# A change to a kernel

A Trainium2 kernel in raw Bass. Each change is traced through the code before it is run; then its result is given, and at the end why.

## The inputs

From the reference program:

~~~python
D_MODEL = 1024
BATCH = 1
SEQ = 256
DEPTH = 1
CTX_LEN = 256
GRID_W = 64
HEAD_DIM = 64
GQA_HEADS = 8
GQA_KV_HEADS = 2
GQA_GROUP = GQA_HEADS // GQA_KV_HEADS
DIFF_HEADS = 4
DIFF_V_DIM = 2 * HEAD_DIM
MIX_WIDTH = GQA_HEADS * HEAD_DIM + DIFF_HEADS * DIFF_V_DIM
A_Q_COLS = GQA_HEADS * HEAD_DIM
A_KV_COLS = GQA_KV_HEADS * HEAD_DIM
B_QK_COLS = DIFF_HEADS * 2 * HEAD_DIM
B_V_COLS = DIFF_HEADS * DIFF_V_DIM
QKV_COLS = A_Q_COLS + 2 * A_KV_COLS + 2 * B_QK_COLS + B_V_COLS
Q_BLOCK = 128
ROPE_THETA = 10000.0
N_EXPERTS = 32
TOP_K = 4
D_FF = D_MODEL
SWIGLU_ALPHA = 1.702
SWIGLU_LIMIT = 7.0
EXPERT_BLOCK = 128
N_MOD = 6
EPS = 1e-6
DEPTH_2 = 2
N_MIXERS = 2
N_RET = (DEPTH_2 + 1) // 2
N_S5 = DEPTH_2 // 2
RET_HEADS = 4
RET_DK = D_MODEL // RET_HEADS
RET_DV = 2 * RET_DK
RET_QK = RET_HEADS * RET_DK
RET_V = RET_HEADS * RET_DV
RET_PROJ = 2 * RET_QK + 2 * RET_V
RET_CHUNK = 128
ROPE_BASE = 10000.0
S5_GROUP = 16
S5_GROUPS = D_MODEL // S5_GROUP
S5_STATE = 64
def setup_inputs(seed=0):
    out = dict(first_inputs(seed))
    for name, value in second_inputs(seed + 1).items():
        if name != "x":
            out[name + "_2"] = value
    return out
def setup_inputs(seed=0):
    import zlib
    import numpy as np
    out = dict(_drawn_inputs(seed))
    spreads = {}
    factors = {'g_attn': 3.538,
     'gqa_q_norm': 8.0,
     'gqa_k_norm': 8.0,
     'b_router': 3.978,
     'b_in': 8.0,
     'b_out': 8.0,
     's5_lam_re_2': 64.0,
     's5_log_dt_2': 16.211,
     's5_b_re_2': 25.743,
     's5_b_im_2': 24.979,
     's5_c_re_2': 23.706,
     's5_c_im_2': 28.024,
     'ffn_conv_b_2': 5.172,
     'final_norm_g_2': 7.944,
     'diff_subln': 3.825,
     's5_lam_im_2': 5.839}
    for name, (base, spread) in spreads.items():
        noise = np.random.default_rng([zlib.crc32(name.encode()), seed]).standard_normal(out[name].shape)
        drawn = base * np.exp(spread * noise) if base else spread * noise
        out[name] = __import__('jax').numpy.asarray(drawn.astype(out[name].dtype))
    for name, factor in factors.items():
        out[name] = (out[name] * factor).astype(out[name].dtype)
    return out
~~~

## The kernel

This version passes the check below. Parts that the changes do not touch are left out, as marked.

~~~python
from contextlib import ExitStack
import numpy as np
import concourse.bass as bass
from concourse import mybir
F32 = mybir.dt.float32
I32 = mybir.dt.int32
U32 = mybir.dt.uint32
ALU = mybir.AluOpType
ACT = mybir.ActivationFunctionType
AX_X = mybir.AxisListType.X
P = 128
T = 256
TT = T // P
D = 1024
KD = D // P
# ... lines 16 to 21 left out
ATT_SCALE = HD ** -0.5
# ... lines 23 to 33 left out
RET_HEADS = 4
# ... lines 35 to 38 left out
GROUPS = 64
STATE = 64
GROUP = 16
S5_PAIRS = GROUPS // 2
LAG = 4
S5_CHUNKS = T // LAG
# ... lines 45 to 55 left out
BANK = 512
# ... lines 57 to 82 left out
def constants():
    c = np.zeros((P, N_CONST), np.float32)
    def put(name, a):
        at, width = CONST[name]
# ... lines 87 to 92 left out
    for d in range(P):
        first = d % 32 < 16
# ... lines 95 to 108 left out
    half = P
# ... lines 110 to 114 left out
    decay = np.zeros((P, RET_HEADS, 2, T))
# ... lines 116 to 122 left out
STEP_SLABS = [2, 1, 1, 1] * 4
MOD_KEYS = ([("ada", s) for s in range(12)] + [("ada2", 0, s) for s in range(12)]
# ... lines 125 to 131 stand in the diff
    assert next(keys, None) is None
    return steps
ATT_SLABS = attention_slabs()
# ... lines 135 to 153 stand in the diff
    uses = [0] * 4
    turn = {"among": (0, 1, 2, 3), "next": 0}
    def take_turns(*banks):
        turn.update(among=banks, next=0)
    def chunk(*keys):
        for k in keys:
            assert k not in chunks
            chunks[k] = len(chunks)
            b = turn["among"][turn["next"] % len(turn["among"])]
            bank[k], use[k] = b, uses[b]
            uses[b] += 1
            turn["next"] += 1
    def slab(key, n):
        for i in range(n):
            chunk((key, i))
        slabs[key] = len(chunks)
    chunk(("norm", 1), ("norm", 0))
    for key in MOD_KEYS[:4]:
# ... lines 172 to 184 left out
        for group in ended:
            chunk(("cols", group))
        for key in ATT_SLABS[t]:
# ... lines 188 to 193 left out
    slab("wo0", 2)
    slab("wo1", 2)
    chunk(("norm", 2), ("router", 0), ("htok", 0), ("htok", 1), ("htok", 2), ("htok", 3), ("pos", 0),
# ... lines 197 to 204 stand in the diff
        slab(("rv", s), 2)
    for s in range(4):
        slab(("rg", s), 2)
    for step in RET_STEPS:
# ... lines 209 to 226 stand in the diff
    chunk(("norm", 6))
    for s in range(2):
        slab(("s5in", s), 2)
# ... lines 230 to 247 left out
    for key in SLAB_KEYS[SLABS_1:]:
# ... lines 249 to 253 left out
        at, freed[key] = queue.pop(0)
# ... lines 255 to 260 left out
    def __init__(self, eng, sem, base=0):
        self.eng, self.sem, self.base, self.n = eng, sem, base, 0
    def mark(self, ins):
        ins.then_inc(self.sem, 1)
        self.n += 1
    def link(self, ins):
        self.mark(ins)
        self.eng.wait_ge(self.sem, self.base + self.n)
def transformer_blocks_kernel(nc, small, const, xT, cT, pos, w_ada, w_qkv, w_o, w_router, w_in,
# ... lines 270 to 272 left out
    with ctx:
        def sb(name, shape, dt=F32):
            return ctx.enter_context(nc.sbuf_tensor(name, shape, dt))
        def sem(name):
            return ctx.enter_context(nc.semaphore(name))
# ... lines 278 to 281 left out
        sq = sb("sq", [P, KD, T])
        rstd = sb("rstd", [P, 4, T])
        mod = sb("mod", [P, 48, 2])
        mod2 = sb("mod2", [P, 2, 48])
        aff = sb("aff", [P, 8, KD])
        tiny = sb("tiny", [P, 640])
# ... lines 288 to 292 left out
        def con(name, *dims):
            at, width = CONST[name]
            return consts[:, at:at + width]
# ... lines 296 to 298 left out
        def flat(ap):
            return ap.rearrange("p a b -> p (a b)")
# ... lines 301 to 322 left out
        rows = rope_t
# ... lines 324 to 342 left out
        bias = cut(2, 16)
# ... lines 344 to 362 left out
        h2 = cut(KD, T)
        after_h2 = cut.at
        rq = cut(8, T)
        rk = cut(8, T)
        rv = cut(TT, 2048)
        rg = cut(16, T)
        cos2 = cut(T)
        sin2 = cut(T)
# ... lines 371 to 377 stand in the diff
        after_val = cut.at
        conv = after_decay[:, 0:4 * T].rearrange("p (a b) -> p a b", b=2 * T)
# ... lines 380 to 401 left out
        assert HELD[1] == HELD[0] + 1 and HELD[3] == HELD[2] + 1
        s5_g = flat(ring[:, HELD[0]:HELD[0] + 2, :]).rearrange("p (u c n) -> p u c n", u=S5_PAIRS, c=2)
        s5_c_pow = flat(ring[:, HELD[2]:HELD[2] + 2, :]).rearrange("p (u c n) -> p u c n", u=S5_PAIRS, c=2)
# ... lines 405 to 410 stand in the diff
        in_frame = spare.rearrange("p (c u t) -> p c u t", c=2, t=S5_CHUNKS)
        scanned = after_decay[:, 0:1024].rearrange("p (c u t) -> p c u t", c=2, t=S5_CHUNKS)
        states = [state_0, state_1]
        decay_t = flat(sq[:]).rearrange("p (u t) -> p u t", t=S5_CHUNKS)
        d_eye = spare.rearrange("p (u n) -> p u n", n=32)
        s5 = tiny[:, 0:14 * S5_PAIRS].rearrange("p (a b) -> p a b", b=S5_PAIRS)
# ... lines 417 to 436 left out
        acc_ready = sem("acc_ready")
        acc_free = [sem(f"acc_free{b}") for b in range(4)]
        rows_used = sem("modulation_rows_used")
# ... lines 440 to 442 left out
        affine_ready = sem("affine_ready")
# ... lines 444 to 473 left out
        sin_ready = sem("sin_ready")
        ret_tanh = sem("ret_tanh")
# ... lines 476 to 482 stand in the diff
        rout_ready = sem("rout_ready")
        rout_added = sem("rout_added")
# ... lines 485 to 505 left out
        s5_decay = sem("s5_decay")
# ... lines 507 to 516 left out
        dve_step = sem("dve_step")
        act_step = sem("act_step")
        pool_step = sem("pool_step")
        class ExpertSems:
            def __init__(self):
# ... lines 522 to 535 left out
                self.step = sem("expert_step")
# ... lines 537 to 539 left out
        def cols(w, n0, n1):
            return w[:, n0:n1].rearrange("(k p) n -> p k n", p=P)
        def source(key):
            kind, s = (key, 0) if isinstance(key, str) else (key[0], key[-1])
# ... lines 544 to 572 left out
        def slab(key):
            return in_ring(SLOT[key], source(key))
        def bank(key):
            return psum[:, BANK_OF[key], :]
        def half(key, m):
            return psum[:, BANK_OF[key], T * m:T * m + T]
        def two(ap):
            return ap.rearrange("p (a b) -> p a b", a=2)
        def over_tiles(ap, n):
            return ap.unsqueeze(1).to_broadcast([P, n, ap.shape[-1]])
        def read_ready(eng, key):
            eng.wait_ge(acc_ready, CHUNK[key] + 1)
        def read_done(ins, key):
            ins.then_inc(acc_free[BANK_OF[key]], 1)
        def copied(eng, key):
            eng.wait_ge(acc_free[BANK_OF[key]], USE[key] + 1)
        EARLY_KEYS = [("rout", s) for s in range(EARLY_ROUT)]
        def slab_left(eng, key):
            if key in MOD_NUMBER:
                eng.wait_ge(rows_used, MOD_NUMBER[key] + 1)
# ... lines 593 to 627 left out
        }
        def squares(i, k):
# ... lines 630 to 638 stand in the diff
            at_decay = CONST["decay"][0]
            sp.dma_start(smalls[:, 0:SMALL_FIRST], small[:, 0:SMALL_FIRST]).then_inc(small_in, 16)
# ... lines 641 to 714 left out
        def _(pe):
# ... lines 716 to 726 left out
            def features(key, rhs, per_chunk, k_tiles=KD, m_tiles=4, first=None):
                arrived(key)
                w = slab(key)
                for m in range(m_tiles):
                    c = (key, m // per_chunk)
                    if m % per_chunk == 0:
                        begin(c)
                    width = BANK // per_chunk
                    for k in range(k_tiles):
                        if m == 0 and first:
                            first(k)
                        r = rhs(k)
                        n, at = r.shape[-1], (m % per_chunk) * width
                        ins = nc.tensor.matmul(bank(c)[:, at:at + n], w[:, k, m * P:m * P + P], r,
                                               start=(k == 0), stop=(k == k_tiles - 1))
                    if m % per_chunk == per_chunk - 1:
                        end(ins)
# ... lines 744 to 751 left out
            def norm(i):
# ... lines 753 to 755 left out
                    ins = nc.tensor.matmul(half(("norm", i), 0), con("ones"), sq[:, k, :],
                                           start=(k == 0), stop=(k == KD - 1))
                end(ins)
            def h_tiles(i):
                return lambda k: pe.wait_ge(h_ready, H_BASE[i] + k + 1)
            def modulation_rows(key):
                group, s = MOD_NUMBER[key] // 4, MOD_NUMBER[key] % 4
                b = ROWS_BANK[group]
                arrived(key)
                w = slab(key)
                for k in range(KD):
                    q = k % 4
                    at = cond32[:, k, 6 - 2 * s:38 - 2 * s] if key[0] == "ada" else cond32_2[:, k, 3 - s:35 - s]
                    ins = nc.tensor.matmul(psum[32 * q:32 * q + 32, b, :], at, w[:, k, :],
                                           start=(s == 0 and k < 4), stop=(s == 3 and k >= 4))
                ins.then_inc(rows_used, 1)
            def modulation_cols(group):
                key = ("cols", group)
                begin(key)
                pe.wait_ge(rows_copied, group + 1)
                for m in range(4):
                    ins = nc.tensor.matmul(bank(key)[:, 8 * m:8 * m + 8], rows_of(group)[:, m * P:m * P + P],
                                           con("pick"), start=True, stop=True)
                end(ins)
# ... lines 780 to 911 left out
                nc.tensor.matmul(psum[:, 4 + i, :], con("ones"), flat(sq[:, 2 * i:2 * i + 2, :]),
                                 start=True, stop=True).then_inc(onorm_ready, 1)
# ... lines 914 to 942 left out
            nc.tensor.matmul(b[:, 0:E], con("before"), mask[:, 0, :], start=True, stop=True)
            nc.tensor.matmul(b[:, E:2 * E], con("ones"), mask[:, 0, :], start=True, stop=False)
            nc.tensor.matmul(b[:, E:2 * E], con("before"), mask[:, 1, :], start=False, stop=True)
            nc.tensor.matmul(b[:, 2 * E:3 * E], con("ones"), mask[:, 0, :], start=True, stop=False)
            end(nc.tensor.matmul(b[:, 2 * E:3 * E], con("ones"), mask[:, 1, :], start=False, stop=True))
# ... lines 948 to 985 left out
            def experts(s, halves, i, full, ring_slot):
                width = CAP * halves
                def rows(j, act, k_tiles, n_slabs, banks, j0):
# ... lines 989 to 1052 left out
            for k in range(KD):
                pe.wait_ge(squares_ready, squares(3, k))
                nc.tensor.matmul(half(("norm", 3), 0), con("ones"), sq[:, k, :], start=(k == 0), stop=(k == KD - 1))
# ... lines 1056 to 1063 stand in the diff
                arrived(("rv", s))
                tokens(("rv", s), lambda k, t: h2[:, k, t * P:t * P + P], TT, BANK)
# ... lines 1066 to 1075 left out
            for step in RET_STEPS:
                kind, h = step[0], step[1]
                if kind == "rout":
                    pe.wait_ge(ret_done, RET_HEADS - 1)
                    arrived(step)
# ... lines 1081 to 1122 stand in the diff
            for s in range(EARLY_ROUT, 4):
                features(("rout", s), lambda k: rg[:, k, :], 2, k_tiles=16, m_tiles=2)
# ... lines 1125 to 1142 left out
            def sum_k():
                pe.wait_ge(s5_c_powers, 1)
                pe.wait_ge(s5_g_copied, 4)
                for j in range(8):
                    for c in range(2):
                        for q in range(4):
                            ins = nc.tensor.matmul(psum[32 * q:32 * q + 32, 4 + j // 4, P * (j % 4):P * (j % 4) + P],
                                                   b_block[:, c, 4 * j + q, :], s5_c_pow[:, 4 * j + q, c, :],
# ... lines 1151 to 1171 stand in the diff
                    pe.wait_ge(s5_k_copied, 1)
                else:
# ... lines 1174 to 1247 left out
        def _(act):
            own = Steps(act, act_step)
            def norm(i):
# ... lines 1251 to 1256 left out
                if i < 2:
                    nc.scalar.activation(sq[:], src[:], ACT.Square).then_inc(squares_ready, 1)
                    return
                for n in range(4):
# ... lines 1261 to 1264 left out
                    if i == 5 and n < EARLY_ROUT:
                        act.wait_ge(rout_added, n + 1)
# ... lines 1267 to 1270 left out
            def guesses(pairs, n, signal):
# ... lines 1272 to 1274 left out
                for out, _ in pairs:
                    nc.scalar.activation(out, out, ACT.Exp, scale=-0.5).then_inc(signal, 1)
            def guess(key, out, width, n, signal):
                read_ready(act, key)
                guesses([(out, bank(key)[:, 0:width])], n, signal)
# ... lines 1280 to 1282 left out
            def scale_and_shift(i):
# ... lines 1284 to 1291 left out
                act.wait_ge(affine_ready, AFFINE[i])
                for k in range(KD):
                    act.wait_ge(normed_ready, 4 * norm_turn(i) + k // 2 + 1)
                    nc.scalar.activation(out[:, k, :], out[:, k, :], ACT.Identity,
# ... lines 1296 to 1302 stand in the diff
            act.wait_ge(small_in, 16)
            for n, name in enumerate(("cond", "cond2")):
# ... lines 1305 to 1319 left out
            def copy(key, out, width=BANK, scale=1.0):
                read_ready(act, key)
                src = bank(key)[:, 0:width]
                if len(out.shape) == 3:
                    src = src.rearrange("p (a b) -> p a b", b=out.shape[2])
                read_done(nc.scalar.activation(out, src, ACT.Copy, scale=scale), key)
# ... lines 1326 to 1330 left out
            nc.scalar.activation(sq[:, 0:4, :], q_all[:, 0:4, :], ACT.Square).then_inc(qk_square, 1)
            nc.scalar.activation(flat(sq[:, 4:6, :]), k_all[:, 0, :], ACT.Square).then_inc(qk_square, 1)
# ... lines 1333 to 1341 left out
            def probabilities(u):
# ... lines 1343 to 1345 left out
                nc.scalar.activation(probs[:, u % 4, :], psum[:, 4 + u % 2, :], ACT.Exp,
                                     bias=soft[:, u, 0:1], scale=ATT_SCALE, accum_out=soft[:, u, 1:2]
                                     ).then_inc(probs_ready, 1)
            def copy_turned(t, a):
# ... lines 1350 to 1358 left out
                nc.scalar.activation(turned_at(t, a)[:, :, b * P:b * P + P], src, ACT.Copy).then_inc(pt_ready, 1)
# ... lines 1360 to 1392 left out
            def copy_bank(s, out, src, signal):
                nc.scalar.activation(out, src, ACT.Copy).then_inc(signal, 1)
# ... lines 1395 to 1423 left out
            norm(3)
            act.wait_ge(variance_ready, 1)
            own.link(nc.scalar.activation(flat(rstd[:, 0:2, :]), flat(rstd[:, 2:4, :]), ACT.Ln))
# ... lines 1427 to 1438 stand in the diff
                elif s == 1:
                    act.wait_ge(s5_dt, 2)
                    nc.scalar.activation(s5[:, 1, :], s5[:, 1, :], ACT.Exp).then_inc(s5_exp, 1)
                elif s == 2:
                    act.wait_ge(s5_angle, 1)
                    for n in range(2):
                        nc.scalar.activation(s5[:, 4 + n, :], s5[:, 2 + n, :], ACT.Sin).then_inc(s5_exp, 1)
            for s in range(4):
                for c in range(2):
# ... lines 1448 to 1454 left out
                    nc.scalar.activation(rot[:, n % 2, :], bank(key), ACT.Tanh, scale=0.5).then_inc(ret_tanh, 1)
            nc.scalar.preload_act_table_set(LN_AND_EXP)
            act.wait_ge(ret_gate, 8)
            for step in RET_STEPS:
                kind, h = step[0], step[1]
                if kind == "ada2":
                    for group in groups_ending([step]):
                        copy_rows(group)
# ... lines 1463 to 1477 stand in the diff
                    at = PART * part + 2 * n
                    ins = nc.scalar.activation(s5_g[:, at:at + 2].rearrange("p u c n -> p (u c n)"),
                                               psum[:, 4 + n, :], ACT.Copy)
                ins.then_inc(s5_g_copied, 1)
            def copy_k():
                act.wait_ge(s5_zeroed, 1)
                act.wait_ge(s5_k_summed, 1)
                for q in range(4):
                    src = flat(psum[32 * q:32 * q + 32, 4:6, :]).rearrange("p (j n) -> p j n", n=P)
                    for lag in range(LAG):
                        ins = nc.scalar.activation(s5_k[32 * lag:32 * lag + 32, q:S5_PAIRS:4, 32 * lag:P],
                                                   src[:, :, 0:P - 32 * lag], ACT.Copy)
                ins.then_inc(s5_k_copied, 1)
            def ffn(layer):
                norm(5 + 2 * layer)
                apply(5 + 2 * layer)
                if layer == 0:
                    act.wait_ge(s5_b_turned, 1)
# ... lines 1496 to 1501 stand in the diff
                    for c in range(2):
                        n = 2 * s + c
# ... lines 1504 to 1511 left out
                        for a in range(2):
                            k = 2 * m + a
                            ins = nc.scalar.activation(conv[:, m % 2, a * T:a * T + T], half(key, a), ACT.Identity,
                                                       scale=w[:, 2, k:k + 1], bias=b[:, k:k + 1])
# ... lines 1516 to 1521 left out
                if layer == 0:
                    for q in range(4):
                        for lag in range(LAG):
# ... lines 1525 to 1531 stand in the diff
                                     ).then_inc(conv_tanh, 1)
# ... lines 1533 to 1538 stand in the diff
                key = (("s5in", part // 2), part % 2)
                read_ready(act, key)
                src = two(bank(key)).rearrange("p m (t a) -> p m t a", a=LAG)
# ... lines 1542 to 1562 left out
            for part in range(S5_PARTS):
                act.wait_ge(s5_gelu_in, part + 1)
                nc.scalar.activation(y_of(part), y_of(part), ACT.Tanh, scale=GELU_C).then_inc(s5_gelu_t, 1)
# ... lines 1566 to 1584 left out
        def _(dve):
            own = Steps(dve, dve_step)
            V = nc.vector
            def refine(src, y, v, t, n, guess_sem, count):
                dve.wait_ge(guess_sem, count)
                own.link(V.tensor_scalar(v, src, -0.5 / n, -0.5 * EPS, ALU.mult, ALU.add))
                own.link(V.tensor_tensor(t, y, y, ALU.mult))
                own.link(V.tensor_tensor(t, t, v, ALU.mult))
                ins = V.scalar_tensor_tensor(out=y, in0=t, scalar=1.5, in1=y, op0=ALU.add, op1=ALU.mult)
                return ins
            def norm(i):
# ... lines 1596 to 1600 left out
                for n in range(4):
                    V.tensor_tensor(out[:, 2 * n:2 * n + 2, :], src[:, 2 * n:2 * n + 2, :],
                                    over_tiles(rstd[:, 0, :], 2), ALU.mult).then_inc(normed_ready, 1)
# ... lines 1604 to 1612 left out
            def modulation(group):
                key = ("cols", group)
                read_ready(dve, key)
                at = 16 * (group % 3)
                if group < 3:
                    src = bank(key)[:, 0:32].rearrange("p (m s c) -> p s m c", s=4, c=2)
                    out = mod[:, at:at + 16, :].rearrange("p (s m) c -> p s m c", m=4)
                    b = sml("b_ada")[:, at:at + 16].rearrange("p (s m) -> p s m", m=4)
                    ins = V.tensor_tensor(out, src, b.unsqueeze(3).to_broadcast([P, 4, 4, 2]), ALU.add)
                else:
                    layer = group // 3 - 1
                    src = bank(key)[:, 0:32].rearrange("p (m n) -> p n m", n=8)[:, 0:4, :]
                    out = mod2[:, layer, at:at + 16].rearrange("p (s m) -> p s m", m=4)
                    b = sml("b_ada2")[:, 48 * layer + at:48 * layer + at + 16].rearrange("p (s m) -> p s m", m=4)
                    ins = V.tensor_tensor(out, src, b, ALU.add)
                read_done(ins, key)
# ... lines 1629 to 1633 left out
            dve.wait_ge(dve_step, own.n)
            own.mark(V.scalar_tensor_tensor(out=aff[:, 0, :], in0=mod[:, 8:16, 1], scalar=1.0, in1=sml("g_attn"),
                                            op0=ALU.add, op1=ALU.mult))
            V.scalar_tensor_tensor(out=aff[:, 1, :], in0=mod[:, 8:16, 0], scalar=1.0, in1=sml("g_attn"),
                                   op0=ALU.add, op1=ALU.mult).then_inc(affine_ready, 1)
# ... lines 1639 to 1654 left out
            for n_done, i in enumerate(i for after in ROPES_AFTER for i in after):
# ... lines 1656 to 1667 left out
                dve.wait_ge(dve_step, own.n)
# ... lines 1669 to 1705 left out
            V.scalar_tensor_tensor(out=aff[:, 2, :], in0=mod[:, 32:40, 0], scalar=1.0, in1=sml("g_ffn"),
                                   op0=ALU.add, op1=ALU.mult).then_inc(affine_ready, 1)
# ... lines 1708 to 1710 left out
            V.tensor_scalar(aff[:, 4, :], mod2[:, 0, 32:40], 1.0, None, ALU.add).then_inc(affine_ready, 1)
# ... lines 1712 to 1732 left out
            def x_complete(keys):
                for key in keys:
                    copied(dve, key)
                V.memset(tiny[:, 499:500], 0.0).then_inc(x_ready, 1)
# ... lines 1737 to 1751 left out
            V.tensor_tensor(top_e[:, :, 0:TOP_K], top[:, :, 0:TOP_K],
                            top[:, :, 0:1].to_broadcast([P, TT, TOP_K]), ALU.subtract).then_inc(top_ready, 1)
# ... lines 1754 to 1800 left out
            def experts(s, halves, i, experts_of, b, next_experts, next_b):
                width = CAP * halves
                step = Steps(dve, s.step, i * 9)
# ... lines 1804 to 1813 left out
                dve.wait_ge(s.step, step.base + step.n)
# ... lines 1815 to 1839 left out
            def last_scattered(s, n):
# ... lines 1841 to 1845 left out
                dve.wait_ge(dve_step, own.n)
                for c in range(4):
# ... lines 1848 to 1857 left out
                    dve.wait_ge(dve_step, own.n)
                    dve.sem_inc(x_moe, 1)
            own.link(V.memset(y_slot, 0.0))
            own.link(V.memset(g_slot, 0.0))
            for c in range(2):
                dve.sem_inc(moe.x_free[c], 1)
            for c in range(2):
                dve.sem_inc(moe.y_copied, 1)
# ... lines 1866 to 1868 left out
            dve.wait_ge(dve_step, own.n)
            n_flags = (BLOCKS - 1) * E
            own.link(V.tensor_tensor_scan(out=cum, data0=con("ones")[:, 0:n_flags], data1=flat(flags), initial=0.0,
                                          op0=ALU.mult, op1=ALU.add))
# ... lines 1873 to 1893 left out
            V.memset(tiny[:, 499:500], 0.0).then_inc(x_ready, 1)
# ... lines 1895 to 1900 left out
            dve.wait_ge(dve_step, own.n)
# ... lines 1902 to 1907 left out
            for n in range(4):
                V.tensor_tensor(h2[:, 2 * n:2 * n + 2, :], x[:, 2 * n:2 * n + 2, :],
                                over_tiles(rstd[:, 1, :], 2), ALU.mult).then_inc(normed_ready, 1)
# ... lines 1911 to 1914 left out
            dve.wait_ge(dve_step, own.n)
# ... lines 1916 to 1927 left out
            reduce_angle(rk[:, 0, :], rk[:, 1, :], rot[:, 0, T:2 * T], rot[:, 0, 0:T]).then_inc(angle_ready, 1)
            dve.wait_ge(sin_ready, 2)
            for n, (name, dst) in enumerate((("rq", rq), ("rk", rk))):
                for h in range(RET_HEADS):
# ... lines 1932 to 1936 left out
                    dve.wait_ge(dve_step, own.n)
                    copied(dve, key)
                    own.mark(V.tensor_tensor(dst[:, 2 * h, :], a[:, 0, :], b[:, 1, :], ALU.subtract))
# ... lines 1940 to 1945 stand in the diff
            dve.wait_ge(s5_exp, 1)
            own.link(V.tensor_tensor(row(10), im, row(0), ALU.mult))
# ... lines 1948 to 1981 left out
            V.memset(tiny[:, 639:640], 0.0).then_inc(s5_ab, 1)
            for s in range(4):
                for c in range(2):
# ... lines 1985 to 1991 left out
                    copied(dve, key)
                    V.memset(tiny[:, 499:500], 0.0).then_inc(ret_gate, 1)
            dve.wait_ge(decay_in, 16)
# ... lines 1995 to 2033 stand in the diff
                    k = 2 * s + m
                    ins = V.scalar_tensor_tensor(out=x[:, k, :], in0=psum[:, 6 + s, T * m:T * m + T],
# ... lines 2036 to 2039 left out
                ins.then_inc(rout_added, 1)
# ... lines 2041 to 2043 left out
            dve.wait_ge(dve_step, own.n)
            dve.wait_ge(rout_added, EARLY_ROUT)
# ... lines 2046 to 2051 stand in the diff
                    key = (("up", layer, n // 2), n % 2)
                    dve.wait_ge(conv_start, 22 * layer + 2 * m + 2)
                    ps = two(bank(key))
                    cv = two(conv[:, m % 2, :])
                    for lag in (1, 2):
# ... lines 2057 to 2065 left out
                        if lag == 1:
                            dve.wait_ge(dve_step, own.n)
                    dve.wait_ge(dve_step, own.n)
                    copied(dve, key)
                    V.memset(tiny[:, 499:500], 0.0).then_inc(conv_ready, 1)
# ... lines 2071 to 2090 left out
            dve.wait_ge(s5_decay, 1)
# ... lines 2092 to 2096 left out
            def to_frame(part):
# ... lines 2098 to 2102 left out
                dve.wait_ge(dve_step, own.n)
# ... lines 2104 to 2109 left out
                dve.wait_ge(dve_step, own.n)
            def from_frame(part):
# ... lines 2112 to 2118 left out
                dve.sem_inc(s5_state, 1)
# ... lines 2120 to 2124 left out
            def gelu_out(part):
# ... lines 2126 to 2131 left out
                dve.sem_inc(s5_gelu, 1)
# ... lines 2133 to 2169 left out
            dve.wait_ge(dve_step, own.n)
# ... lines 2171 to 2174 left out
        def _(pool):
            own = Steps(pool, pool_step)
            G = nc.gpsimd
# ... lines 2178 to 2181 left out
            pool.dma_start(rot[:, 0, 0:T].bitcast(I32), pos).then_inc(pos_in, 16)
            pool.wait_ge(pos_in, 16)
            G.tensor_copy(rk[:, 0, :], rot[:, 0, 0:T].bitcast(I32)).then_inc(pos_ready, 1)
            read_ready(pool, ("ro", RET_HEADS - 1, 1))
            pool.wait_ge(ret_done, RET_HEADS)
# ... lines 2187 to 2202 left out
            def in_blocks(out, a, at):
                for c in range(2):
                    for g in range(2):
                        own.mark(G.tensor_scalar(out[:, c, :, at + GROUP * g:at + GROUP * g + GROUP], a[:, c],
                                                 con("state_mask")[:, g:g + 1], None, ALU.mult))
# ... lines 2208 to 2213 stand in the diff
                    times(b_power[:, 0], b_power[:, 1], b_turned[:, 0, of_half], b_turned[:, 1, of_half],
                          p_r[:, of_half], p_i[:, of_half], (ALU.subtract, ALU.add))
                    in_blocks(b_powers[n], b_power, 32 * lag)
                    pool.wait_ge(pool_step, own.n)
                G.memset(tiny[:, 638:639], 0.0).then_inc(s5_b_powers, 1)
# ... lines 2219 to 2223 left out
            for lag in range(LAG):
# ... lines 2225 to 2227 left out
                if lag == 0:
                    pool.wait_ge(s5_g_turned, 4)
                    G.memset(s5_k[:], 0.0).then_inc(s5_zeroed, 1)
# ... lines 2231 to 2263 left out
            G.memset(tab_t[:, 0:1], 0.0).then_inc(s5_table, 1)
# ... lines 2265 to 2268 left out
            G.memset(tiny[:, 638:639], 0.0).then_inc(s5_c_powers, 1)
            own.link(G.tensor_tensor(eye, con("fold")[:, 0:32], con("fold")[:, 32:64], ALU.add))
# ... lines 2271 to 2276 stand in the diff
                a = s5_k[rows_of_lag, :, 32 * lag:32 * lag + 32]
# ... lines 2278 to 2287 stand in the diff
    a = {k: np.asarray(v) for k, v in inputs.items()}
    def columns(v):
# ... lines 2290 to 2343 left out
~~~

## The check

Each version is built for the chip and then run in the instruction-level simulator with its race detector on. The run must end, and the outputs must be finite and agree with the reference within bounds. A version can fail by a data race, a semaphore race, a deadlock, NaN or inf, wrong values, a read of memory that it has not written, or a refusal by the build. The simulator fills memory that was never written with NaN and refuses most reads of bytes that still belong to an earlier tile.

## Change 1, to the kernel above

~~~diff
--- before.py
+++ after.py
@@ -125,7 +125,7 @@
             + [("ada2", 1, s) for s in range(12)])
 MOD_NUMBER = {key: n for n, key in enumerate(MOD_KEYS)}
 MOD_GROUPS = len(MOD_KEYS) // 4
-ROWS_BANK = [4, 0, 1, 0, 1, 0, 4, 5, 4]
+ROWS_BANK = [4, 0, 1, 0, 1, 0, 5, 4, 6]
 def attention_slabs():
     keys = iter(MOD_KEYS[4:24])
     steps = [[next(keys) for _ in range(n)] for n in STEP_SLABS]
@@ -135,19 +135,12 @@
 def groups_ending(keys):
     return [MOD_NUMBER[key] // 4 for key in keys if MOD_NUMBER[key] % 4 == 3]
 def retention_steps():
-    steps = ["ada2", ("rs", 0), "ada2"]
+    steps = [("rs", 0)]
     for h in range(RET_HEADS):
-        steps += [("ro", h, 0), ("ro", h, 1), "ada2", ("rmean", h)]
+        steps += [("ada2", 1, 4 + h), ("ro", h, 0), ("ro", h, 1)]
         if h < RET_HEADS - 1:
-            steps += [("rs", h + 1)]
-        if h < RET_HEADS - 1:
-            steps += ["ada2", ("rvar", h), "ada2"]
-        else:
-            steps += [("rout", 0), ("rvar", h), ("rout", 1)]
-    s = iter(range(12))
-    steps = [("ada2", 1, next(s)) if step == "ada2" else step for step in steps]
-    assert next(s, None) is None
-    return steps
+            steps += [("rs", h + 1), ("rvar", h)]
+    return steps + [("cols", 7), ("rout", 0), ("rvar", RET_HEADS - 1), ("rout", 1)]
 RET_STEPS = retention_steps()
 def plan():
     chunks, slabs, bank, use = {}, {}, {}, {}
@@ -197,8 +190,11 @@
           ("gates", 0), *(("bout", i) for i in range(4)))
     before_loop = len(slabs)
     chunk(("norm", 3))
-    for s in range(2):
-        slab(("rq", s), 2)
+    for key in MOD_KEYS[24:28]:
+        slab(key, 0)
+    slab(("rq", 0), 2)
+    chunk(("cols", 6))
+    slab(("rq", 1), 2)
     for s in range(2):
         slab(("rk", s), 2)
     for s in range(4):
@@ -209,18 +205,22 @@
         if step[0] == "rout":
             continue
         if step[0] == "ada2":
-            if step[2] in (4, 8):
-                chunk(("cols", MOD_NUMBER[step] // 4 - 1))
             slab(step, 0)
         else:
             chunk(step)
-    chunk(("cols", MOD_GROUPS - 1))
     for s in range(4):
         slab(("rout", s), 0 if s < EARLY_ROUT else 1)
     def ffn(layer):
+        if layer == 0:
+            slab(MOD_KEYS[32], 0)
         chunk(("norm", 5 + 2 * layer))
+        if layer == 0:
+            for key in MOD_KEYS[33:]:
+                slab(key, 0)
         for s in range(11):
             slab(("up", layer, s), 2)
+            if layer == 0 and s == 0:
+                chunk(("cols", 8))
         for s in range(8):
             slab(("down", layer, s), 1)
     ffn(0)
@@ -371,7 +371,8 @@
         rot = cut(2, 2 * T)
         rs = flat(sq[:, 4:6, :])
         ro = cut(4, T)
-        rows2 = rot
+        turned_rows = [flat(rg[:, 0:2, :]), rot[:, 0, :], con("decay")[:, 0:BANK]]
+        v_mean = tiny[:, 460:476]
         after_decay = con("decay")
         cut = Carve(after_h2)
         val = cut(KF, T)
@@ -405,6 +406,7 @@
         at = CONST["rope_perm"][0]
         assert CONST["fold"][0] - at >= 1024
         spare = consts[:, at:at + 1024]
+        ro_of = [ro, spare.rearrange("p (a b) -> p a b", b=T)]
         c_t = [spare[:, 512 * n:512 * n + 512].rearrange("p (a b) -> p a b", b=GROUP) for n in range(2)]
         b_block = after_decay.rearrange("p (c u n) -> p c u n", c=2, n=32)
         tab_t, tab_u = spare[:, 0:BANK], spare[:, BANK:2 * BANK]
@@ -476,7 +478,7 @@
         ret_gate = sem("ret_gate")
         ret_qk = sem("ret_qk")
         ret_s = sem("ret_s")
-        ret_o = sem("ret_o")
+        v_centered = sem("v_centered")
         ret_sq = sem("ret_sq")
         ret_guess = sem("ret_guess")
         ret_done = sem("ret_done")
@@ -630,9 +632,9 @@
             return 2 - i if i < 2 else 2 + 4 * (norm_turn(i) - 2) + k // 2 + 1
         def norm_turn(i):
             return NORM_ORDER.index(i)
-        AFFINE = {0: 1, 1: 1, 2: 2, 3: 3, 5: 3, 6: 4, 7: 4}
+        AFFINE = {0: 1, 1: 1, 2: 2, 3: 3, 5: 3, 6: 4, 7: 5}
         def rows_of(group):
-            return (rows if group < 6 else rows2)[:, group % 2, :]
+            return rows[:, group % 2, :] if group < 6 else turned_rows[group - 6]
         block = ctx.enter_context(nc.Block())
         @block.sync
         def _(sp):
@@ -1056,8 +1058,11 @@
                 ins = nc.tensor.matmul(psum[:, 4, 0:T], g_square[:, k:k + 1].to_broadcast([P, P]), sq[:, k, :],
                                        start=(k == 0), stop=(k == KD - 1))
             end(ins)
-            for s in range(2):
-                features(("rq", s), lambda k: h2[:, k, :], 2, first=h_tiles(3) if s == 0 else None)
+            for key in MOD_KEYS[24:28]:
+                modulation_rows(key)
+            features(("rq", 0), lambda k: h2[:, k, :], 2, first=h_tiles(3))
+            modulation_cols(6)
+            features(("rq", 1), lambda k: h2[:, k, :], 2)
             for s in range(2):
                 features(("rk", s), lambda k: h2[:, k, :], 2)
             for s in range(4):
@@ -1081,42 +1086,34 @@
                     rout_tiles(h, 0, 12)
                     continue
                 if kind == "ada2":
-                    if step[2] in (4, 8):
-                        modulation_cols(MOD_NUMBER[step] // 4 - 1)
                     modulation_rows(step)
+                    continue
+                if kind == "cols":
+                    modulation_cols(step[1])
                     continue
                 begin(step)
                 if kind == "rs":
                     for m in range(TT):
                         for j in range(2):
-                            ins = nc.tensor.matmul(half(step, m), rk[:, 2 * h + j, m * P:m * P + P],
-                                                   rq[:, 2 * h + j, :], start=(j == 0), stop=(j == 1))
+                            ins = nc.tensor.matmul(half(step, m)[:, m * P:T], rk[:, 2 * h + j, m * P:m * P + P],
+                                                   rq[:, 2 * h + j, m * P:T], start=(j == 0), stop=(j == 1))
                 elif kind == "ro":
                     c = step[2]
                     if c == 0:
                         pe.wait_ge(ret_s, h + 1)
                         if h == 0:
-                            for s in range(4):
-                                for t in range(TT):
-                                    copied(pe, (("rv", s), t))
+                            pe.wait_ge(v_centered, 8)
                     for m in range(2):
                         for t in range(TT):
                             at = h * 512 + (2 * c + m) * P
-                            ins = nc.tensor.matmul(half(step, m), rv[:, t, at:at + P],
-                                                   rs[:, t * T:t * T + T], start=(t == 0), stop=(t == 1))
-                elif kind == "rmean":
-                    copied(pe, ("ro", h, 0))
-                    copied(pe, ("ro", h, 1))
-                    for k in range(4):
-                        ins = nc.tensor.matmul(half(step, 0), con("ones"), ro[:, k, :],
-                                               start=(k == 0), stop=(k == 3))
+                            ins = nc.tensor.matmul(half(step, m)[:, t * P:T], rv[:, t, at:at + P],
+                                                   rs[:, t * T + t * P:t * T + T], start=(t == 0), stop=(t == 1))
                 else:
                     pe.wait_ge(ret_sq, h + 1)
                     for k in range(4):
                         ins = nc.tensor.matmul(half(step, 0), con("ones"), sq[:, k, :],
                                                start=(k == 0), stop=(k == 3))
                 end(ins)
-            modulation_cols(MOD_GROUPS - 1)
             pe.wait_ge(ret_done, RET_HEADS)
             for s in range(EARLY_ROUT):
                 rout_tiles(s, 12, 16).then_inc(rout_ready, 1)
@@ -1151,21 +1148,27 @@
                                                    start=(c == 0), stop=(c == 1))
                 ins.then_inc(s5_k_summed, 1)
             def ffn(layer):
+                if layer == 0:
+                    pe.wait_ge(rout_added, 1)
+                    modulation_rows(MOD_KEYS[32])
                 norm(5 + 2 * layer)
                 if layer == 0:
                     turn_b()
+                    for key in MOD_KEYS[33:]:
+                        modulation_rows(key)
                 for s in range(11):
                     features(("up", layer, s), lambda k: h2[:, k, :], 2,
                              first=h_tiles(5 + 2 * layer) if s == 0 else None)
+                    if layer == 0 and s == 0:
+                        modulation_cols(8)
                     if layer == 0 and 4 <= s < 8:
                         turn_g(s - 4)
                 for s in range(8):
-                    if layer == 0 and s == 6:
-                        sum_k()
                     features(("down", layer, s), lambda k: val[:, k, :], 1, k_tiles=KF, m_tiles=1,
                              first=(lambda k: pe.wait_ge(act_ready, 11 * layer + k // 2 + 1)) if s == 0 else None)
             ffn(0)
             norm(6)
+            sum_k()
             def chunk_inputs(part):
                 copied(pe, (("s5in", part // 2), part % 2))
                 if part < 2:
@@ -1296,7 +1299,7 @@
                                          scale=aff[:, row, k:k + 1], bias=shift[:, k:k + 1]
                                          ).then_inc(h_ready, 1)
             def copy_rows(group):
-                if group >= 2:
+                if 2 <= group < 6:
                     read_ready(act, ("cols", group - 2))
                 act.wait_ge(rows_used, 4 * group + 4)
                 nc.scalar.activation(rows_of(group), psum[:, ROWS_BANK[group], :], ACT.Copy).then_inc(rows_copied, 1)
@@ -1427,12 +1430,21 @@
             nc.scalar.activation(flat(rstd[:, 0:2, :]), flat(rstd[:, 0:2, :]), ACT.Exp, scale=-0.5
                                  ).then_inc(guess_ready, 1)
             scale_and_shift(3)
+            copy_rows(6)
             act.wait_ge(angle_ready, 1)
             for n, a in enumerate((cos2, sin2)):
                 nc.scalar.activation(a, rot[:, 0, n * T:n * T + T], ACT.Sin).then_inc(sin_ready, 1)
             for s in range(4):
                 for t in range(TT):
-                    copy((("rv", s), t), rv[:, t, BANK * s:BANK * s + BANK])
+                    key, n = (("rv", s), t), 2 * s + t
+                    v_of_head = rv[:, t, BANK * s:BANK * s + BANK]
+                    read_ready(act, key)
+                    read_done(nc.scalar.activation(v_of_head, bank(key), ACT.Copy, accum_out=v_mean[:, n:n + 1]), key)
+                    copied(act, key)
+                    own.link(nc.scalar.activation(v_mean[:, 8 + n:9 + n], v_mean[:, n:n + 1], ACT.Copy,
+                                                  scale=-1.0 / BANK))
+                    nc.scalar.activation(v_of_head, v_of_head, ACT.Identity, bias=v_mean[:, 8 + n:9 + n]
+                                         ).then_inc(v_centered, 1)
                 if s == 0:
                     act.wait_ge(s5_dt, 1)
                     nc.scalar.activation(s5[:, 0, :], sml("log_dt"), ACT.Exp).then_inc(s5_exp, 1)
@@ -1463,15 +1475,16 @@
                 elif kind == "ro":
                     c = step[2]
                     if c == 0 and h:
-                        act.wait_ge(ret_done, h)
-                    copy(step, ro[:, 2 * c:2 * c + 2, :])
-                elif kind == "rmean":
-                    act.wait_ge(ret_o, h + 1)
-                    if h:
                         read_ready(act, ("rvar", h - 1))
-                    nc.scalar.activation(sq[:, 0:4, :], ro[:], ACT.Square).then_inc(ret_sq, 1)
+                    if c == 0 and h >= 2:
+                        act.wait_ge(ret_done, h - 1)
+                    read_ready(act, step)
+                    ins = nc.scalar.activation(flat(sq[:, 2 * c:2 * c + 2, :]), bank(step), ACT.Square)
+                    if c == 1:
+                        ins.then_inc(ret_sq, 1)
+                    copy(step, ro_of[h % 2][:, 2 * c:2 * c + 2, :])
                 elif kind == "rvar":
-                    guess(step, rstd[:, 0, :], T, 512, ret_guess)
+                    guess(step, rstd[:, 3 * (h % 2), :], T, 512, ret_guess)
             def copy_g(part):
                 act.wait_ge(s5_g_turned, part + 1)
                 for n in range(4):
@@ -1496,6 +1509,7 @@
                     for c in range(2):
                         ins = nc.scalar.activation(flat(b_turned[:, c]), psum[:, 4 + c, :], ACT.Copy)
                     ins.then_inc(s5_b_copied, 1)
+                    copy_rows(8)
                 w = sml("conv_w").rearrange("p (l c k) -> p l c k", l=2, c=3)[:, layer]
                 b = sml("conv_b").rearrange("p (l k) -> p l k", l=2)[:, layer]
                 for s in range(11):
@@ -1525,7 +1539,6 @@
                             out = d_lag[32 * lag:32 * lag + 32, :].rearrange("p (j q) -> p j q", q=4)[:, :, q]
                             ins = nc.scalar.activation(out, sml("s5_d")[32 * q:32 * q + 32, :], ACT.Copy)
                     ins.then_inc(s5_d_copied, 1)
-                    copy_k()
             def tanh(layer, m):
                 act.wait_ge(conv_ready, 11 * layer + m + 1)
                 nc.scalar.activation(conv_t[:, m % 2, :], conv[:, m % 2, :], ACT.Tanh, scale=0.5
@@ -1533,6 +1546,7 @@
             ffn(0)
             norm(6)
             apply(6)
+            copy_k()
             def lagged(part, q):
                 return slice(PART * part + q, PART * part + PART, 4)
             for part in range(S5_PARTS):
@@ -1940,6 +1954,10 @@
                     V.tensor_tensor(dst[:, 2 * h + 1, :], a[:, 1, :], b[:, 0, :], ALU.add).then_inc(ret_qk, 1)
                     dve.wait_ge(dve_step, own.n)
                     dve.wait_ge(ret_qk, 4 * n + h + 1)
+                    if n == 0 and h == 1:
+                        modulation(6)
+                        copied(dve, ("cols", 6))
+                        V.tensor_scalar(aff[:, 5, :], mod2[:, 1, 8:16], 1.0, None, ALU.add).then_inc(affine_ready, 1)
             row = lambda n: s5[:, n, :]
             re, im = sml("lam_re"), sml("lam_im")
             V.memset(tiny[:, 639:640], 0.0).then_inc(s5_dt, 1)
@@ -1995,39 +2013,32 @@
             for step in RET_STEPS:
                 kind, h = step[0], step[1]
                 key = step
-                if kind == "ada2":
-                    if step[2] in (5, 9):
-                        modulation(MOD_NUMBER[step] // 4 - 1)
+                if kind == "cols":
+                    modulation(h)
                 elif kind == "rs":
                     read_ready(dve, key)
                     if h:
                         read_ready(dve, ("ro", h - 1, 1))
                     mask_h = con("decay")[:, 2 * T * h:2 * T * h + 2 * T]
-                    read_done(V.tensor_tensor(rs, bank(key), mask_h, ALU.mult), key)
+                    own.mark(V.tensor_tensor(rs[:, 0:T], half(key, 0), mask_h[:, 0:T], ALU.mult))
+                    read_done(V.tensor_tensor(rs[:, T + P:2 * T], half(key, 1)[:, P:T], mask_h[:, T + P:2 * T],
+                                              ALU.mult), key)
                     copied(dve, key)
-                    V.memset(tiny[:, 499:500], 0.0).then_inc(ret_s, 1)
-                elif kind == "rmean":
-                    read_ready(dve, key)
-                    own.link(V.tensor_scalar(rstd[:, 3, :], half(key, 0), 1.0 / 512, None, ALU.mult))
-                    ins = V.tensor_tensor(ro, ro, over_tiles(rstd[:, 3, :], 4), ALU.subtract)
-                    read_done(ins, key)
-                    copied(dve, key)
-                    V.memset(tiny[:, 499:500], 0.0).then_inc(ret_o, 1)
+                    dve.wait_ge(dve_step, own.n)
+                    dve.sem_inc(ret_s, 1)
                 elif kind == "rvar":
                     read_ready(dve, key)
-                    read_done(refine(half(key, 0), rstd[:, 0, :], rstd[:, 1, :], rstd[:, 2, :], 512, ret_guess,
-                                     h + 1), key)
+                    y = rstd[:, 3 * (h % 2), :]
+                    read_done(refine(half(key, 0), y, rstd[:, 1, :], rstd[:, 2, :], 512, ret_guess, h + 1), key)
                     copied(dve, key)
-                    own.link(V.tensor_tensor(ro, ro, over_tiles(rstd[:, 0, :], 4), ALU.mult))
+                    o = ro_of[h % 2]
+                    copied(dve, ("ro", h, 0))
+                    copied(dve, ("ro", h, 1))
+                    own.link(V.tensor_tensor(o, o, over_tiles(y, 4), ALU.mult))
                     g = rg[:, 4 * h:4 * h + 4, :]
-                    V.scalar_tensor_tensor(out=flat(g), in0=flat(ro), scalar=0.5, in1=flat(g), op0=ALU.mult,
+                    V.scalar_tensor_tensor(out=flat(g), in0=flat(o), scalar=0.5, in1=flat(g), op0=ALU.mult,
                                            op1=ALU.mult).then_inc(ret_done, 1)
                     dve.wait_ge(ret_done, h + 1)
-            modulation(MOD_GROUPS - 1)
-            for group in range(6, MOD_GROUPS):
-                copied(dve, ("cols", group))
-            own.mark(V.tensor_scalar(aff[:, 5, :], mod2[:, 1, 8:16], 1.0, None, ALU.add))
-            V.tensor_scalar(aff[:, 6, :], mod2[:, 1, 32:40], 1.0, None, ALU.add).then_inc(affine_ready, 1)
             for s in range(EARLY_ROUT):
                 dve.wait_ge(rout_ready, s + 1)
                 for m in range(2):
@@ -2046,6 +2057,10 @@
             x_complete(keys)
             def ffn(layer):
                 norm(5 + 2 * layer)
+                if layer == 0:
+                    modulation(8)
+                    copied(dve, ("cols", 8))
+                    V.tensor_scalar(aff[:, 6, :], mod2[:, 1, 32:40], 1.0, None, ALU.add).then_inc(affine_ready, 1)
                 w = sml("conv_w").rearrange("p (l c k) -> p l c k", l=2, c=3)[:, layer]
                 for m in range(11):
                     n = m + 11
@@ -2208,6 +2223,8 @@
             pool.wait_ge(s5_b_copied, 1)
             b_power = c_f[1][:, :, 0:16, :]
             for n in range(2):
+                if n == 1:
+                    pool.wait_ge(rows_used, len(MOD_KEYS))
                 of_half = slice(16 * n, 16 * n + 16)
                 for lag in range(LAG):
                     p_r, p_i = powers(LAG - lag)
@@ -2271,6 +2288,11 @@
             pool.wait_ge(s5_d_copied, 1)
             own.link(G.tensor_tensor(d_eye, eye.unsqueeze(1).to_broadcast([P, S5_PAIRS, 32]),
                                      d_lag.unsqueeze(2).to_broadcast([P, S5_PAIRS, 32]), ALU.mult))
+            read_ready(pool, ("norm", 6))
+            own.mark(G.memset(decay_t[:, :, 0:1], 0.0))
+            own.link(G.tensor_copy(decay_t[:, :, 1:], s5[:, 0, :].unsqueeze(2).to_broadcast([P, S5_PAIRS, S5_CHUNKS - 1])))
+            G.memset(tiny[:, 638:639], 0.0).then_inc(s5_decay, 1)
+            pool.wait_ge(s5_decay, 1)
             pool.wait_ge(s5_k_copied, 1)
             for lag in range(LAG):
                 rows_of_lag = slice(32 * lag, 32 * lag + 32)
@@ -2278,10 +2300,6 @@
                 own.mark(G.tensor_tensor(a, a, d_eye[rows_of_lag], ALU.add))
             pool.wait_ge(pool_step, own.n)
             G.memset(tiny[:, 638:639], 0.0).then_inc(s5_k_ready, 1)
-            read_ready(pool, ("norm", 6))
-            own.mark(G.memset(decay_t[:, :, 0:1], 0.0))
-            own.link(G.tensor_copy(decay_t[:, :, 1:], s5[:, 0, :].unsqueeze(2).to_broadcast([P, S5_PAIRS, S5_CHUNKS - 1])))
-            G.memset(tiny[:, 638:639], 0.0).then_inc(s5_decay, 1)
 def kernel(**inputs):
     import concourse.bacc as bacc
     from concourse.bass_utils import run_bass_kernel_spmd
~~~

### Trace

1. Hunks in order.
- `ROWS_BANK`: groups 6, 7, 8 move from banks 4, 5, 4 to 5, 4, 6.
- `retention_steps`: "rmean" goes; per head one `ada2` slab, `ro`, `rs`, `rvar`; a `("cols", 7)` step is added.
- `plan`: slabs 24..27 and `("cols", 6)` go near `rq`; slabs 32..35 and `("cols", 8)` go into ffn(0).
- Buffers: `turned_rows` (in `rg`, `rot`, `decay`), `v_mean` = `tiny[:, 460:476]`, `ro_of[1]` = `spare`.
- Semaphores: `ret_o` becomes `v_centered`; `AFFINE[7]` becomes 5.
- PE: triangular `rs`/`ro`, rows and cols moved, `sum_k` after `norm(6)`.
- ACT: `copy_rows(6)` and `(8)` moved, values centred, squares taken from PSUM, `copy_k` after `apply(6)`.
- DVE: modulation 6, 7, 8 moved; `rs` in two pieces; no mean.
- Pool: a `rows_used` wait; the `decay_t` block and `s5_decay` now precede the `s5_k` additions.

2. Do plan and PE issue the same chunk order? PE runs rows 24..27, `rq` 0, cols 6, `rq` 1, as planned. In the loop h=0 gives ada2 28, ro, ro, rs 1, rvar 0; h=3 gives ada2 31, ro, ro; then cols 7, rout 0, rvar 3, rout 1. `plan` skips rout and makes `("cols", 7)` by `chunk(step)`. In ffn(0): key 32, norm 5, keys 33..35, up 0, cols 8. All agree.

3. Are the rows copied once each, in order? `groups_ending` on ada2 slab 7 (number 31) gives group 7. `copy_rows(6)` waits `rows_used` 28, 7 waits 32, 8 waits 36. `modulation_cols` waits `rows_copied` 7, 8, 9. The ACT loop has no branch for "cols", so it skips that kind.

4. Banks of the rows. Group 8 opens in bank 6 after `pe.wait_ge(rout_added, 1)`, which is signalled when DVE has consumed `psum[:, 6 + 0]`. Its key 32 is followed by `norm(5)` and `turn_b`, whose results ACT reads in banks 4 and 5, so the open group keeps its bits. `turn_g(0)` at s=4 comes after cols 8, which waits for the copy out of bank 6. Group 7 leaves bank 4 before cols 7, hence before `turn_b`.

5. Can ACT overwrite `rows_of(8)`, which is `conv[:, 0, :]`, before cols 8 reads it? DVE pairs `n = m + 11` with conv, so the first conv write belongs to n=11, in slab up 5. PE writes that bank after cols 8, and matmuls complete in program order. Likewise `rg` receives gate data only from chunks issued after cols 6, and `rot[:, 0]` is free after `act.wait_ge(ret_gate, 8)`.

6. Centred values. For s=0, t=0, n=0: the accumulator goes to column 460, `copied(act, key)` orders it, column 468 gets -1/512 of it, `own.link` orders that, and Identity adds it. The last is n=7, columns 467 and 475. PE waits `v_centered` 8. `s5` ends at 448, so it does not overlap; other uses of `tiny` are left out. Mean removal over 512 value columns commutes with the sum over tokens, so the result is the same.

7. Triangular matmuls. `rs` m=1 writes columns 128..255 of its half, and DVE reads only those. `ro` t=0 covers 0..255 with start; t=1 adds onto 128..255. The m=1 start clears bits of the same bank, but the m=0 group has finished. The Trainium skill's PSUM page says clearing touches bits and not data, so the first half survives. `rs[:, T:T+P]` is neither written nor read.

8. Reuse by heads. At h=2 ACT waits `ret_done` 1 before writing `ro_of[0]` and, later, `rstd[:, 0]`; head 0 has finished with both. `sq[:, 0:4]` is guarded by `read_ready(act, ("rvar", h - 1))`. `rs` is guarded by `("ro", h - 1, 1)`. No cycle: rout 0 waits `ret_done` 3, which comes from rvar 2, earlier on DVE.

9. Affine counts. aff5 needs `mod2[:, 1, 8:16]`, group 6, and signals 4. aff6 needs 32:40, group 8, and signals 5. Each follows a `copied` wait on its own group. DVE has modulated group 7 before its use in norm 7.

10. `sum_k` and `copy_k`. PE: norm 6, `sum_k`, then s5in. ACT: `apply(6)`, then `copy_k`. Pool before `s5_k_copied` waits only for `("norm", 6)`, which PE issues before `sum_k`. There is no cycle, and `chunk_inputs` for parts 0 and 1 waits `s5_k_copied` before reusing banks.

11. What did the Pool order protect? `d_eye = spare.rearrange(...)` covers all 1024 columns of `spare`, and `in_frame = spare.rearrange(...)` covers the same bytes. The additions `G.tensor_tensor(a, a, d_eye[rows_of_lag], ALU.add)` read `d_eye` for lag 0..3. Before the change they ended with `pool.wait_ge(pool_step, own.n)`, then `s5_k_ready`, and only later `s5_decay`. DVE's printed `dve.wait_ge(s5_decay, 1)` stands just ahead of `to_frame`, so it also proved that `d_eye` was dead.

12. After the change `s5_decay` fires before Pool waits `s5_k_copied` and before any `d_eye` read. Does something else hold DVE? Part 0's inputs on PE wait `s5_k_copied`, the event that starts Pool's additions, and not `s5_k_ready`. From that point PE → DVE `to_frame(0)` and Pool's four additions run side by side. The GPSIMD page puts two-input work near 2.6 cycles an element; 1024 elements is about 2.2 us per addition, about 9 us for four, ample time for an overlap. The body of `to_frame` is left out, but its name and the frame shape (2 x 8 x 64) make it the writer of `in_frame`. A separate unseen `s5_k_ready` wait ahead of it would close this; none is printed.

13. The added `pool.wait_ge(s5_decay, 1)` orders Pool only after its own signal and does not hold DVE. `decay_t` itself is safe: it waits for `("norm", 6)`, the last PE read of `sq` before `decay_t` is written.

14. Weighing: the head loop, modulation moves and banks close. The remaining fault is Pool's read of `d_eye` against DVE's write of `in_frame` in the same `spare` bytes, unordered once `s5_decay` is signalled early. The forecast is a data race there, with the unseen DVE lines as the residual doubt.

Verdict before the run: it fails with a data race (chance of passing: 27 in 100).

### Result

The version passed the check. It also gave the right result on a Trainium2 chip.

## Why change 1 passed

A near version failed with a data race:

~~~text
RaceCondition: Single-core race (core 0)
WRITE(rstd) without proper synchronization with prior op READ(rstd) which is DVE instruction #821, but this WRITE is only synchronized with DVE instructions through #820.
Prior Instruction I-6933 : DVE TensorTensor wait:S[acc_free0]>=19 out=[dt.float32@arena_set+15872:[[17040, 128], [1, 1024]]] in=[dt.float32@arena_set+15872:[[17040, 128], [1, 1024]], dt.float32@rstd_set:[[1024, 128], [0, 4], [1, 256]]] op=AluOpType.mult  update:S[dve_step]++1
[cut]
~~~

From that version to this one:

~~~diff
--- before.py
+++ after.py
@@ -1485,5 +1485,5 @@
                     copy(step, ro_of[h % 2][:, 2 * c:2 * c + 2, :])
                 elif kind == "rvar":
-                    guess(step, rstd[:, 0, :], T, 512, ret_guess)
+                    guess(step, rstd[:, 3 * (h % 2), :], T, 512, ret_guess)
             def copy_g(part):
                 act.wait_ge(s5_g_turned, part + 1)
@@ -2029,11 +2029,11 @@
                 elif kind == "rvar":
                     read_ready(dve, key)
-                    read_done(refine(half(key, 0), rstd[:, 0, :], rstd[:, 1, :], rstd[:, 2, :], 512, ret_guess,
-                                     h + 1), key)
+                    y = rstd[:, 3 * (h % 2), :]
+                    read_done(refine(half(key, 0), y, rstd[:, 1, :], rstd[:, 2, :], 512, ret_guess, h + 1), key)
                     copied(dve, key)
                     o = ro_of[h % 2]
                     copied(dve, ("ro", h, 0))
                     copied(dve, ("ro", h, 1))
-                    own.link(V.tensor_tensor(o, o, over_tiles(rstd[:, 0, :], 4), ALU.mult))
+                    own.link(V.tensor_tensor(o, o, over_tiles(y, 4), ALU.mult))
                     g = rg[:, 4 * h:4 * h + 4, :]
                     V.scalar_tensor_tensor(out=flat(g), in0=flat(o), scalar=0.5, in1=flat(g), op0=ALU.mult,
@@ -2224,4 +2224,6 @@
             b_power = c_f[1][:, :, 0:16, :]
             for n in range(2):
+                if n == 1:
+                    pool.wait_ge(rows_used, len(MOD_KEYS))
                 of_half = slice(16 * n, 16 * n + 16)
                 for lag in range(LAG):
@@ -2291,4 +2293,5 @@
             own.link(G.tensor_copy(decay_t[:, :, 1:], s5[:, 0, :].unsqueeze(2).to_broadcast([P, S5_PAIRS, S5_CHUNKS - 1])))
             G.memset(tiny[:, 638:639], 0.0).then_inc(s5_decay, 1)
+            pool.wait_ge(s5_decay, 1)
             pool.wait_ge(s5_k_copied, 1)
             for lag in range(LAG):
~~~

With the mean's `ret_o` wait gone, and ACT's wait on `ret_done` moved from h to h - 1, the reciprocal-root guess for the next head can start on ACT while DVE is still normalising the current head. The place most easily broken is therefore `rstd`. The near version kept one slot: `guess(step, rstd[:, 0, :], T, 512, ret_guess)`, beside the DVE read `over_tiles(rstd[:, 0, :], 4)`. Its message shows a write of `rstd` not ordered after that TensorTensor multiply, whose operand pattern `[0, 4], [1, 256]` is the broadcast. The writer is not named in what is printed. Of the two writers of that slot that the repair moves, DVE's `refine` comes after `own.link` has waited for the multiply, which leaves ACT's guess for the following head.

The passing version alternates: `rstd[:, 3 * (h % 2), :]` gives slots 0, 3, 0, 3, leaving 1 and 2 to DVE's scratch. Slot 0 returns only at h=2, after `act.wait_ge(ret_done, h - 1)`, that is `ret_done` 1. That increment sits on the multiply into `g`, which DVE issues after `own.link` has waited for the read of `y`. At h=3 the wait is `ret_done` 2, which covers slot 3 in the same way. The two Pool waits that the diff also adds, on `rows_used` and `s5_decay`, come after Pool's `pool.wait_ge(ret_done, RET_HEADS)`, so they order nothing inside the head loop.

The deciding rule comes from the message and the code: a write by another engine needs a semaphore path from the prior read's completion. The pass settles the simulator, and the stated chip run gave the right result.

The trace in hindsight. Step 12 went wrong. It took "`to_frame(0)` and Pool's four additions run side by side" from the shared bytes of `d_eye` and `in_frame`, and inferred the writer and its place from a name and a frame shape. What was printed did not establish that nothing orders the two: `s5_k_ready` is still signalled after the additions, and its waiter was never identified, so a missing order was asserted, not traced. The run reported no race on `spare`. Step 14 then ranked this as the forecast although it rested on a wait not being among the printed lines. Which line orders the pair is not shown.

Step 8 did reach the real risk, noting that ACT waits `ret_done` 1 before `rstd[:, 0]` at h=2, but gave it one sentence: it did not walk h=1 and slot 3, nor h=3. Steps 1 to 7 also never took up Pool's `pool.wait_ge(rows_used, len(MOD_KEYS))` beyond listing it, nor what it guards. Step 4 is worded as if the result of `norm(5)` lay in banks 4 and 5 beside that of `turn_b`; a planned chunk such as `("norm", 5)` lies in banks 0 to 3, as `uses = [0] * 4` shows, and the step's conclusion stands. Step 10 says that Pool waits only for `("norm", 6)` before `s5_k_copied`; it also waits for `s5_d_copied`, which ACT signals before `copy_k`, and for its own `s5_decay`, so there is still no cycle.

To carry over. When a removed stage frees one engine to run a head ahead, check each buffer shared between heads for a wait tied to its last reader. Shared bytes alone do not make a race until the waits of both sides have been traced.
